# A change to a kernel

A Trainium2 kernel in raw Bass. Each change is traced through the code before it is run; then its result is given, and at the end why.

## The inputs

From the reference program:

~~~python
D_MODEL = 1024
BATCH = 1
SEQ = 256
DEPTH = 2
N_MIXERS = 4
ROPE_THETA = 500000.0
Q_BLOCK = 128
LN_EPS = 1e-5
RMS_EPS = 1e-6
MAX_POS_OFFSET = 4096
DIFF_HEADS = 8
DIFF_HEAD_DIM = 64
FOX_HEADS = 16
FOX_HEAD_DIM = 64
MLA_HEADS = 16
MLA_NOPE = 64
MLA_ROPE = 32
MLA_V = 64
MLA_Q_RANK = 384
MLA_KV_RANK = 256
MOBA_HEADS = 16
MOBA_HEAD_DIM = 64
MOBA_BLOCK = 256
MOBA_TOPK = 3
MOBA_Q_CHUNK = 32
PARTIAL_ROT = 64 // 4
D_FF = 2816
CONV_WIDTH = 3
DEEPNORM_ALPHA = (2 * DEPTH) ** 0.25
DEEPNORM_BETA = (8 * DEPTH) ** -0.25
DEPTH_2 = 1
N_MEM = 256
GRID_W = 64
HY_W = 512
NA_HEADS = 8
NA_HEAD_DIM = 64
NA_W = NA_HEADS * NA_HEAD_DIM
NA_WIN_ROWS = 8
NA_WIN_COLS = 16
SC_W = 512
XA_HEADS = 4
XA_HEAD_DIM = D_MODEL // XA_HEADS
HY_ORDER = 2
HY_EMB = 33
HY_HIDDEN = 64
HY_FAST_DECAY = 0.3
HY_SLOW_DECAY = 1.5
HY_TARGET = 1e-2
N_BRANCH = 3
EPS = 1e-6
PROJ_W = 3 * HY_W + 3 * NA_W + 3 * SC_W + N_BRANCH * D_MODEL
_drawn_inputs = setup_inputs
def setup_inputs(seed=0):
    out = dict(first_inputs(seed))
    for name, value in second_inputs(seed + 1).items():
        if name != "x":
            out[name + "_2"] = value
    return out
def setup_inputs(seed=0):
    import zlib
    import numpy as np
    out = dict(_drawn_inputs(seed))
    spreads = {}
    factors = {'diff_lambda_q1': 4.266,
     'diff_lambda_k1': 3.093,
     'diff_lambda_q2': 54.924,
     'diff_subln_g': 5.667,
     'ffn_conv_b': 5.989,
     'gate_bias_2': 8.0,
     'hy_b1_2': 8.0,
     'hy_b2_2': 8.0,
     'hy_freq_2': 8.0,
     'hy_bias_2': 3.016,
     'na_rpb_2': 22.806}
    for name, (base, spread) in spreads.items():
        noise = np.random.default_rng([zlib.crc32(name.encode()), seed]).standard_normal(out[name].shape)
        drawn = base * np.exp(spread * noise) if base else spread * noise
        out[name] = __import__('jax').numpy.asarray(drawn.astype(out[name].dtype))
    for name, factor in factors.items():
        out[name] = (out[name] * factor).astype(out[name].dtype)
    return out
~~~

## The kernel

This version passes the check below. Parts that the changes do not touch are left out, as marked.

~~~python
import math
from contextlib import ExitStack
import numpy as np
import concourse.bass as bass
from concourse import mybir
F32 = mybir.dt.float32
F32R = mybir.dt.float32r
ALU = mybir.AluOpType
ACT = mybir.ActivationFunctionType
AX = mybir.AxisListType.X
P = 128
S = 256
NT = S // P
D = 1024
KC = D // P
# ... lines 16 to 27 left out
FIRST, _n = {}, 0
for _name, _k in PHASES:
    FIRST[_name] = _n
# ... lines 31 to 33 left out
LOOP = 6
# ... lines 35 to 39 left out
for _name, _k in BANK_STAGES:
    BANK0[_name] = _n
    _n += _k
XKVQ = [("k", 0), ("k", 1), ("k", 2), ("k", 3), ("v", 0), ("q", 0), ("q", 1), ("q", 2), ("v", 1), ("q", 3), ("v", 2), ("v", 3)]
# ... lines 44 to 56 stand in the diff
FILTERS_ALONGSIDE = {1: [("layer", 0)], 3: [("layer", 1)], 5: [("taps", 0, 0)], 6: [("taps", 0, 1)],
                     7: [("spectrum", 0, 0)], 8: [("spectrum", 0, 1), ("taps", 1, 0)], 9: [("taps", 1, 1)],
                     10: [("spectrum", 1, 0)], 11: [("spectrum", 1, 1)]}
def counts_before(stages):
    before, total = {}, {}
    for tag, per_step, steps in stages:
        before[tag] = dict(total)
# ... lines 64 to 74 left out
        out.update(rl=1, p2=2, sq=1, ms=1, ln=1, ov=1)
        out["or"] = 1
    return out
ATT0 = counts_before([("att0", attention_signals("diff"), 8), ("att1", attention_signals("fox"), 8),
                      ("attn", attention_signals("na"), 4), ("attx", attention_signals("xa"), 4)])
# ... lines 80 to 86 stand in the diff
                  ("eps_rms", 1), ("halfpi", 1)]:
    COLS[_name] = (_n, _n + _k)
    _n += _k
NCOLS = _n
ROWS = ["ln1g0", "ln1b0", "ln2g0", "ln2b0", "ln1g1", "ln1b1", "ln2g1", "ln2b1", "ng1", "ng3", "ng5"]
class Unit:
    def __init__(self, g, i=None):
        self.g, self.i = g, i
    def plus(self, k):
        return Unit(self.g + k, self.i)
    def count(self, k=0):
        return self.g + k if self.i is None else self.i * LOOP + (self.g + k)
    @property
    def slot(self):
        return self.g % RAW
    @property
    def loaded(self):
        n = 16 * (self.g // RAW + 1)
        return n if self.i is None else self.i * (16 * LOOP // RAW) + n
def two_blocks_kernel(nc, A):
    ctx = ExitStack()
    with ctx:
        sems = {}
        def sem(name):
            if name not in sems:
                sems[name] = ctx.enter_context(nc.semaphore(name))
            return sems[name]
# ... lines 114 to 119 left out
        def place(name, shape, off, dt=F32):
            return nc.alloc_sbuf_tensor_at(name, shape, dt, offset=off)
        KB = 1024
# ... lines 123 to 125 left out
        x_tok = place("x_tok", [P, NT, D], region(8 * KB))
        scr = region(28 * KB)
        aT_hi = place("aT_hi", [P, KC, S], region(8 * KB), F32R)
        aT_lo = place("aT_lo", [P, KC, S], region(8 * KB), F32R)
        qkv_at = region(24 * KB)
        hysc_at = region(24 * KB)
        yT_at = region(24 * KB)
# ... lines 133 to 136 left out
        def col(name, a=0, b=None):
            lo, hi = COLS[name]
            return cst[:, lo + a:hi if b is None else lo + b]
        ident = col("ident")
        qkv = place("qkv", [P, 8, 768], qkv_at)
        xqkv = place("xqkv", [P, 4, 1536], qkv_at)
        hysc = place("hysc", [P, 24, S], hysc_at)
# ... lines 144 to 150 stand in the diff
        yb_lo = place("yb_lo", [P, 4, S], yT_at + 12 * KB, F32R)
        yc_hi = place("yc_hi", [P, 4, S], yT_at + 16 * KB, F32R)
        yc_lo = place("yc_lo", [P, 4, S], yT_at + 20 * KB, F32R)
        oT_hi = place("oT_hi", [P, KC, S], yT_at, F32R)
        oT_lo = place("oT_lo", [P, KC, S], yT_at + 8 * KB, F32R)
        ox_hi = place("ox_hi", [P, KC, S], hysc_at, F32R)
        ox_lo = place("ox_lo", [P, KC, S], hysc_at + 8 * KB, F32R)
# ... lines 158 to 160 left out
        gmap = place("gmap", [P, D], maps_at)
        bmap = place("bmap", [P, D], maps_at + 4 * KB)
        dft = place("dft", [P, 4, 2, S], maps_at)
        rope_c = place("rope_c", [P, S], small_at)
        rope_s = place("rope_s", [P, S], small_at + KB)
        nrm = place("nrm", [P, NT, D], scr)
# ... lines 167 to 209 left out
        f_min = place("f_min", [16, S], fox_at + 4 * KB)
        f_ones = place("f_ones", [16, S], fox_at + 5 * KB)
        f_cum = place("f_cum", [16, S], fox_at + 6 * KB)
# ... lines 213 to 231 left out
        ps = ctx.enter_context(nc.psum_tensor("ps", [P, 8, 512], F32))
# ... lines 233 to 247 left out
        def next_lo(dve, u):
            if u.g + LO < NUNITS:
                convert_lo(dve, u.plus(LO))
        def run_units(eng, phase, one):
            n, g0 = UNITS[phase], FIRST[phase]
            if n % LOOP == 0 and n > LOOP:
                with eng.Fori(0, n // LOOP) as i:
                    for j in range(LOOP):
                        one(Unit(g0 + j, i), j, i)
            else:
                for j in range(n):
                    one(Unit(g0 + j), j, None)
        def bank(stage, j):
            return j % 2
        def bank_value(stage, j, i=None, body=LOOP, k=0):
            v = BANK0[stage] + j + k
            return v if i is None else i * body + v
        def wait_bank(pe, stage, j, i=None, body=LOOP):
# ... lines 266 to 269 left out
        def t_count(stage, per, k):
            return T_STAGES.index(stage) * per + k
# ... lines 272 to 291 left out
        def _(sp):
# ... lines 293 to 297 left out
            sp.dma_start(x_tok[:, :, :], A["x"].rearrange("(t p) d -> p t d", p=P)).then_inc(sem("x_loaded"), 16)
# ... lines 299 to 313 left out
            for t in range(NT):
                sp.wait_ge(sem("out_ready"), t + 1)
                sp.dma_start(A["out"][t * P:(t + 1) * P, :], x_tok[:, t, :]).then_inc(sem("out_stored"), 16)
            sp.wait_ge(sem("out_stored"), 16 * NT)
        @block.tensor
        def _(pe):
# ... lines 320 to 323 left out
            def transposes(stage, src):
                for b in range(4):
                    if stage == "t_x":
                        pe.wait_ge(sem("x_loaded"), 16)
                    else:
                        pe.wait_ge(sem("src"), 8 * NORMS.index(stage) + 2 * b + 2)
                    for c in range(2):
                        for t in range(NT):
                            k = 2 * b + c
                            mm = pe.transpose(ps[:, 4 + b, c * S + t * P:c * S + t * P + P], src[:, t, k * P:(k + 1) * P],
                                              first_ident[:, :] if stage == "t_x" else ident)
# ... lines 335 to 372 stand in the diff
                    hi = w_hi[u.g % HI][:, :].rearrange("p (k n) -> p k n", k=2)
# ... lines 374 to 395 left out
            def attention(tag, kind, n, unit):
# ... lines 397 to 434 left out
                def values(u):
                    pe.wait_ge(sem("bank_free"), projected(tag, "values", u))
                    if u > 1:
                        pe.wait_ge(sem("att_o_read"), base["o_read"] + u - 1)
# ... lines 439 to 463 left out
                for step, (first, second) in enumerate(ALONGSIDE[tag]):
# ... lines 465 to 468 left out
                    if step >= 2 and kind == "diff":
                        pe.wait_ge(sem("att_sq"), base["sq"] + step - 1)
# ... lines 471 to 476 left out
            def rotate(h):
                pe.wait_ge(sem("bank_free"), projected("att0", "scores", h))
                if h > 0:
                    pe.wait_ge(sem("rot_read"), h)
# ... lines 481 to 496 stand in the diff
            pe.wait_ge(sem("split"), t_count("t_ln1", 4, 4))
            unit = qkv_unit("l1_qkv", None)
# ... lines 499 to 504 left out
            unit(0)
            pe.wait_ge(sem("f_tok"), 1)
# ... lines 507 to 523 stand in the diff
                if layer == 0:
                    pe.wait_ge(sem("hin_loaded"), 16 * 6)
                    pe.wait_ge(sem("split"), t_count("t_r0", 4, 4))
# ... lines 527 to 538 left out
            def spectrum(o, part):
                pe.wait_ge(sem("h_mix"), 4 * (o + 1))
                for f in range(2):
# ... lines 542 to 544 left out
                    for t in range(NT):
                        mm = pe.matmul(ps[:, 6 + f, :], dft[:, part, t, f * P:(f + 1) * P], h_s[:, part, t, :],
                                       start=t == 0, stop=t == NT - 1)
# ... lines 548 to 554 stand in the diff
                (unit_b if j < 4 else unit_a)(Unit(FIRST["naqkv"] + j), "naqkv", j)
            pe.wait_ge(sem("spec_read"), 8)
            for o in range(2):
# ... lines 558 to 561 left out
                for k in range(4):
                    for t in range(NT):
# ... lines 564 to 570 stand in the diff
                        for t in range(NT):
# ... lines 572 to 577 stand in the diff
                    for part in range(2):
                        for f in range(2):
                            mm = pe.matmul(ps[:, 4 + k // 2, (k % 2) * S:(k % 2 + 1) * S],
                                           y_f[:, part, f, k * P:(k + 1) * P], dft[:, 2 + part, f, :],
# ... lines 582 to 594 stand in the diff
                for b in range(2):
# ... lines 596 to 602 left out
            transposes("t_mem", mem_tok)
            pe.wait_ge(sem("merged"), 4)
# ... lines 605 to 620 stand in the diff
        def _(act):
# ... lines 622 to 627 left out
            def gains(stage, g, b=None, hi=aT_hi):
                if b is None:
                    for k in range(KC):
                        act.wait_ge(sem("transposed"), t_count(stage, 4, k // 2 + 1))
# ... lines 632 to 636 left out
                for n, hi_banks in ((0, (0,)), (2, (1, 2, 3))):
                    act.wait_ge(sem("transposed"), t_count(stage, 4, n + 1))
# ... lines 639 to 687 left out
            def attention(tag, kind, n, unit=None):
# ... lines 689 to 702 left out
                def outputs(u):
                    ob = ps[:, 2 + u % 2, :]
                    if kind == "diff":
                        act.wait_ge(sem("att_ms"), base["ms"] + u + 1)
                        act.activation(o_r[:, :], ob[:, S:2 * S], ACT.Ln, bias=col("eps_rms")).then_inc(sem("att_ln"), 1)
                        act.wait_ge(sem("att_ln"), base["ln"] + u + 1)
                        act.activation(o_r[:, :], o_r[:, :], ACT.Exp, scale=-0.5).then_inc(sem("att_or"), 1)
                        act.wait_ge(sem("att_ov"), base["ov"] + u + 1)
# ... lines 711 to 717 left out
                    act.activation(dst, src, ACT.Copy).then_inc(sem("att_o_hi"), 1)
                for step, (first, second) in enumerate(ALONGSIDE[tag]):
# ... lines 720 to 727 left out
                    if step < n:
                        p = step % 2
                        act.wait_ge(sem("att_nb"), base["nb"] + step + 1)
# ... lines 731 to 742 left out
            def plain_unit(phase):
                return lambda j: next_hi(act, Unit(FIRST[phase] + j))
            def unit_squares(u, j, i):
                act.wait_ge(sem("w_used"), u.count(1))
# ... lines 747 to 755 stand in the diff
            act.dma_start(cst[:, :], A["cst"]).then_inc(sem("cst_loaded"), 16)
            for b in range(4):
                act.wait_ge(sem("transposed"), b + 1)
                act.activation(aT_hi[:, 2 * b:2 * b + 2, :].rearrange("p a b -> p (a b)"), ps[:, 4 + b, :], ACT.Copy)\
# ... lines 760 to 766 left out
            act.activation(rope_c[:, :], ang_a[:, :], ACT.Sin, scale=-1.0, bias=col("halfpi")).then_inc(sem("rope"), 1)
# ... lines 768 to 777 left out
            plain_unit("l1_qkv")(0)
            act.wait_ge(sem("f_z"), 1)
            act.activation(f_abs[:, :], f_z[:, :], ACT.Abs).then_inc(sem("f_act"), 1)
            act.wait_ge(sem("f_act"), 1)
# ... lines 782 to 787 stand in the diff
                   .then_inc(sem("fox_c"), 1)
            attention("att1", "fox", 8, plain_unit("l1_qkv"))
# ... lines 790 to 796 stand in the diff
                act.activation(h_x[:, :], h_k[:, :], ACT.Sin).then_inc(sem("h_sin"), 1)
            def spectrum(o, part):
                for f in range(2):
                    act.wait_ge(sem("spec_pe"), 4 * o + 2 * part + f + 1)
                    act.activation(spec[:, o, part, f, :], ps[:, 6 + f, :], ACT.Copy).then_inc(sem("spec_read"), 1)
# ... lines 802 to 806 left out
            for o in range(2):
# ... lines 808 to 810 left out
                for j in range(3 * o, 3 * o + 3):
                    plain_unit("naqkv")(j)
            def gate_unit(j):
                plain_unit("gates")(j)
# ... lines 815 to 820 stand in the diff
                act.activation(junk[t][:, :], mem_tok[:, t, :], ACT.Square, accum_out=mx[0][:, t:t + 1]).then_inc(sem("sq_mem"), 1)
# ... lines 822 to 826 left out
            gains("t_mem", col("memg"), hi=memT_hi)
            act.wait_ge(sem("sq_mem"), 2)
            follow("wout", unit_squares)
# ... lines 830 to 843 stand in the diff
                if t == 0:
# ... lines 845 to 851 left out
        def _(dve):
# ... lines 853 to 856 left out
            def link(ins):
                chain[0] += 1
                ins.then_inc(sem("dve_chain"), 1)
# ... lines 860 to 875 stand in the diff
                for t in range(NT):
# ... lines 877 to 885 left out
            def rotate(h):
# ... lines 887 to 889 left out
                dve.tensor_tensor(rot_t[:, :, :], ps[:, 7, :].rearrange("p (a s) -> p a s", a=2),
                                  rope_s[:, None, :].to_broadcast([P, 2, S]), ALU.mult).then_inc(sem("rot_read"), 1)
# ... lines 892 to 894 left out
                dve.tensor_tensor(both, both, rot_t[:, :, :], ALU.add).then_inc(sem("rot_add"), 1)
            def lows(stage, lo=aT_lo, hi=aT_hi, g=None, offset=None):
                def whole(b):
                    dve.wait_ge(sem("transposed"), t_count(stage, 4, b + 1))
# ... lines 899 to 902 left out
                for b in range(4):
                    if offset is not None and b % 2 == 0:
                        whole(b + 1)
                    dve.wait_ge(sem("split_hi"), t_count(stage, 8, 2 * b + 2))
                    both = slice(2 * b, 2 * b + 2)
                    if offset is not None:
                        dve.tensor_tensor(lo[:, both, :], vT[:, both, :], hi[:, both, :], ALU.subtract).then_inc(sem("split"), 1)
                    elif g is None:
                        dve.tensor_tensor(lo[:, both, :], ps[:, 4 + b, :].rearrange("p (c s) -> p c s", c=2), hi[:, both, :],
                                          ALU.subtract).then_inc(sem("split"), 1)
                    else:
# ... lines 914 to 916 left out
                        mm.then_inc(sem("split"), 1)
            def attention(tag, kind, n, unit):
# ... lines 919 to 925 left out
                def maxima(u):
# ... lines 927 to 929 left out
                    for m in range(maps):
# ... lines 931 to 933 left out
                        for t in range(NT):
# ... lines 935 to 938 left out
                            else:
                                add = col("cmask")[:, c0:c0 + n_k] if kind == "diff" else mc[p][:, m, c0:c0 + n_k]
# ... lines 941 to 976 left out
                            dve.wait_ge(sem("att_o_read"), base["o_read"] + u)
                        stt(o_v[:, :], ob[:, 0:S], sub_g[:, 0:1], o_r[:, :], ALU.mult, ALU.mult).then_inc(sem("att_ov"), 1)
# ... lines 979 to 981 left out
                    dve.wait_ge(sem("att_o_hi"), base["o_hi"] + u + 1)
# ... lines 983 to 985 left out
                           .then_inc(sem("att_o_read"), 1)
                    else:
                        dve.tensor_tensor(out_lo[:, u, :], src, out_hi[:, u, :], ALU.subtract).then_inc(sem("att_o_read"), 1)
# ... lines 989 to 1031 left out
                        mm.then_inc(sem("src"), 1)
# ... lines 1033 to 1054 left out
            def ffn(phase, tag, second=False):
# ... lines 1056 to 1058 left out
                def iteration(u, k, i=None, third=True):
# ... lines 1060 to 1088 left out
                    else:
# ... lines 1090 to 1099 left out
                        stt(f_t[:, :, :], f_t[:, :, :], 1.0, f_a[q][:, :, :], ALU.add, ALU.mult).then_inc(sem("bank_free"), 1)
                        dve.wait_ge(sem("bank_free"), bank_value(phase, 2 * k + 1, i, body=4))
# ... lines 1102 to 1122 left out
            dve.wait_ge(sem("cst_loaded"), 16)
# ... lines 1124 to 1131 left out
            unit = unit_with("l0_qkv", qkv_out("l0_qkv"))
# ... lines 1133 to 1136 left out
            dve.tensor_scalar(sub_g[:, :], col("subg"), 1.0 - LAMBDA_INIT, None, ALU.mult).then_inc(sem("lam_ready"), 1)
# ... lines 1138 to 1145 left out
            lows("t_ln0", g=col("ln1g")[:, 0:8], offset=col("ln1b")[:, 0:8])
            ffn("ffn0", "f0")
            dve.wait_ge(sem("x_new1"), 2)
# ... lines 1149 to 1154 stand in the diff
                              f_b[:, None, :].to_broadcast([P, NT, 16]), ALU.add).then_inc(sem("f_tok"), 1)
            unit(0)
# ... lines 1157 to 1170 stand in the diff
            layer_norm("ln2", (sem("bank_free"), BANK0["ffn1"]))
            lows("t_ln2", g=col("ln1g")[:, 8:16], offset=col("ln1b")[:, 8:16])
            ffn("ffn1", "f1")
# ... lines 1174 to 1179 stand in the diff
            def filter_layer(layer):
                dve.wait_ge(sem("h_pe"), layer + 1)
                link(dve.tensor_scalar(h_a[:, :], ps[0:64, 4 + layer, 0:S], col("hb1" if layer == 0 else "hb2")[0:64, :],
# ... lines 1183 to 1186 left out
            def filter_taps(o, t):
# ... lines 1188 to 1195 left out
                dve.tensor_tensor(h_s[:, 0, t, :], h_t[:, :], h_u[:, :], ALU.add).then_inc(sem("h_mix"), 1)
                dve.tensor_tensor(h_s[:, 1, t, :], h_t[:, :], h_u[:, :], ALU.subtract).then_inc(sem("h_mix"), 1)
            def hysc_out(j, i):
                dve.tensor_copy(hysc[:, 2 * j:2 * j + 2, :], ps[:, bank("hysc", j), :].rearrange("p (c s) -> p c s", c=2))\
                   .then_inc(sem("bank_free"), 1)
            unit = unit_with("hysc", hysc_out)
# ... lines 1202 to 1214 left out
            unit = unit_with("naqkv", na_out)
            dve.wait_ge(sem("spec_read"), 8)
# ... lines 1217 to 1223 stand in the diff
                    kr, ki = spec[:, o, 0, f, :], spec[:, o, 1, f, :]
                    if f == 0 and o == 1:
# ... lines 1226 to 1229 left out
                    link(dve.tensor_tensor(y_f[:, 1, f, :], zr, ki, ALU.mult))
                    link(dve.tensor_tensor(y_t[:, :], zi, kr, ALU.mult))
                    mm = dve.tensor_tensor(y_f[:, 1, f, :], y_f[:, 1, f, :], y_t[:, :], ALU.add)
# ... lines 1233 to 1238 stand in the diff
                    mm = stt(cv[0][:, k, :], src[:, k, :], col("hyb")[:, 4 * o + k:4 * o + k + 1],
                             ps[:, 4 + k // 2, (k % 2) * S:(k % 2 + 1) * S], ALU.mult, ALU.add)
                link(mm)
                if o == 0:
                    dve.tensor_tensor(z_s[:, :, :], cv[0][:, :, :], hysc[:, 4:8, :], ALU.mult).then_inc(sem("z_ready"), 1)
                    dve.wait_ge(sem("z_ready"), 1)
                    unit(2)
                else:
                    dve.tensor_tensor(cv[1][:, :, :], cv[0][:, :, :], hysc[:, 8:12, :], ALU.mult).then_inc(sem("ya"), 1)
                    dve.wait_ge(sem("ya"), 1)
# ... lines 1249 to 1261 stand in the diff
                for b in range(2):
                    if b == 0:
# ... lines 1264 to 1270 left out
                    if br == 0:
                        stt(acc, g, 1.0, src, ALU.add, ALU.mult).then_inc(sem("bank_free"), 1)
                    else:
                        stt(m_t[:, :, :], g, 1.0, src, ALU.add, ALU.mult).then_inc(sem("bank_free"), 1)
# ... lines 1275 to 1287 left out
                       .then_inc(sem("src"), 1)
# ... lines 1289 to 1293 left out
            dve.wait_ge(sem("maps_loaded"), 16 * 9)
            follow("wout", scaled)
            post_norm("p0", "x_res0", 4, (sem("bank_free"), BANK0["xkvq"]))
            def x_out(j, i):
                what, head = XKVQ[j]
                at_ = {"q": 0, "k": 512, "v": 1024}[what]
                dve.tensor_copy(xqkv[:, head, at_:at_ + 512], ps[:, bank("xkvq", j), :]).then_inc(sem("bank_free"), 1)
            unit = unit_with("xkvq", x_out)
# ... lines 1302 to 1308 left out
            dve.wait_ge(sem("maps_loaded"), 16 * 10)
            ss_before[0] = 8
            follow("xo", scaled)
            post_norm("p1", "x_res1", 4, (sem("bank_free"), BANK0["ffn2"]))
# ... lines 1313 to 1315 left out
            dve.wait_ge(sem("maps_loaded"), 16 * 11)
            for t in range(NT):
                for h in range(2):
                    dve.wait_ge(sem("ss"), 16 + 2 * t + h + 1)
                    cs = slice(h * 512, (h + 1) * 512)
                    dve.tensor_tensor(nrm[:, t, cs], ps[:, 4 + 2 * t + h, :], gmap[:, cs], ALU.mult).then_inc(sem("acc_read"), 1)
            post_norm("p2", "out_ready", 2, (sem("acc_read"), 2 + 4))
        @block.gpsimd
        def _(pool):
            chain = [0]
            def link(ins):
                chain[0] += 1
                ins.then_inc(sem("pool_chain"), 1)
                pool.wait_ge(sem("pool_chain"), chain[0])
            def load_map(dst, row):
                r = ROWS.index(row)
                pool.dma_start(dst[:, :], A["rows"][r:r + 1, :].to_broadcast([P, D])).then_inc(sem("maps_loaded"), 16)
# ... lines 1333 to 1336 left out
            def layer_norm(tag, n, maps, nxt):
                pool.wait_ge(sem("mv"), n)
                inverse_root(tag, mv[:, :, 1], 1e-5)
# ... lines 1340 to 1348 stand in the diff
                base = ATT0["att1"]
# ... lines 1350 to 1355 left out
                        pool.tensor_tensor(mc[p][:, m, 0:P], col("cmask")[:, 0:P], c[:, 0:P], ALU.add)
                        mm = pool.tensor_tensor(mc[p][:, m, P:384], col("cmask")[:, P:384], c, ALU.add)
# ... lines 1358 to 1370 left out
                    pool.tensor_tensor(b4, b4, col("namask")[:, None, :].to_broadcast([P, 4, S]), ALU.add)\
                        .then_inc(sem("mask_ready"), 1)
            link(pool.memset(mhalf[:, :], -0.5))
            pool.dma_start(fw[:, :, :], A["fw"]).then_inc(sem("fw_loaded"), 16)
            pool.dma_start(f_b[:, :], A["fb"].to_broadcast([P, 16])).then_inc(sem("fw_loaded"), 16)
            pool.dma_start(pos_i[:, :], A["positions"].to_broadcast([P, S])).then_inc(sem("pos_loaded"), 16)
            pool.dma_start(lam_in[:, :, :].rearrange("p a b -> p (a b)"), A["lam"].to_broadcast([P, 256]))\
# ... lines 1378 to 1383 stand in the diff
                pool.wait_ge(sem("rot_done"), h + 1)
                both = qkv[:, h, 0:512].rearrange("p (a s) -> p a s", a=2)
                pool.tensor_tensor(both, both, rope_c[:, None, :].to_broadcast([P, 2, S]), ALU.mult).then_inc(sem("rot_cos"), 1)
# ... lines 1387 to 1397 left out
            pool.wait_ge(sem("att_o"), ATT0["att1"]["o"] + 8)
            for dst, src in ((hw1, "hw1"), (hw2, "hw2"), (hw3, "hw3")):
                pool.dma_start(dst[:, :], A[src]).then_inc(sem("hin_loaded"), 16)
            layer_norm("ln2", 3, 6, ["ln2g1", "ln2b1"])
            layer_norm("ln3", 4, 8, [])
            pool.wait_ge(sem("w_used"), FIRST["ffn1"])
            pool.dma_start(decay[:, :, :, :], A["decay"]).then_inc(sem("hin_loaded"), 16)
            pool.dma_start(dft[:, :, :, :], A["dft"]).then_inc(sem("hin_loaded"), 16)
            pool.wait_ge(sem("w_used"), FIRST["hysc"])
            pool.dma_start(zembT[:, :], A["zembT"]).then_inc(sem("hin_loaded"), 16)
# ... lines 1408 to 1421 left out
            for n in range(3):
                pool.wait_ge(sem("bank_free"), BANK0["hysc"] + 2 * (n + 1))
                short(4 * n, "hyw", 4 * n, hysc, cv).then_inc(sem("hy_conv"), 1)
# ... lines 1425 to 1431 left out
            pool.tensor_copy(yc_hi[:, :, :], hysc[:, 16:20, :]).then_inc(sem("yc_split"), 1)
            pool.wait_ge(sem("yc_split"), 1)
            pool.tensor_tensor(yc_lo[:, :, :], hysc[:, 16:20, :], yc_hi[:, :, :], ALU.subtract).then_inc(sem("yc_split"), 1)
# ... lines 1435 to 1437 left out
            pool.wait_ge(sem("att_o"), ATT0["attn"]["o"] + 4)
            pool.dma_start(mem_tok[:, :, :], A["mem"].rearrange("(t p) d -> p t d", p=P)).then_inc(sem("mem_loaded"), 16)
# ... lines 1440 to 1443 left out
            pool.wait_ge(sem("x_res0"), 2)
# ... lines 1445 to 1449 left out
            pool.wait_ge(sem("x_res1"), 2)
# ... lines 1451 to 1467 left out
def ffn_units(w_in, w_out):
# ... lines 1469 to 1473 left out
    return np.stack(seq + [down[FI - 1]])
def branch_units(w):
# ... lines 1476 to 1483 stand in the diff
            rot[base + j, base + 8 + j] = -1
            rot[base + 8 + j, base + j] = 1
    out["rotT"] = rot.T
# ... lines 1487 to 1491 left out
    out["namask"] = np.tile(win, (2, 4))
# ... lines 1493 to 1500 left out
def fourier():
    j, q = np.arange(S)[:, None], np.arange(S)[None, :] + 0.5
    th = 2 * np.pi * j * q / (2 * S)
    m = [np.cos(th), -np.sin(th), np.cos(th).T / S, -np.sin(th).T / S]
    return np.stack([x.reshape(2, P, S).transpose(1, 0, 2) for x in m], 1).astype(np.float32)
# ... lines 1506 to 1519 left out
def kernel(**a):
# ... lines 1521 to 1525 left out
    hy, na, sc, ga = w_in[:, :1536], w_in[:, 1536:3072], w_in[:, 3072:4608], w_in[:, 4608:]
# ... lines 1527 to 1535 left out
    con.update(ln1g=cols_of(a["ln1_g"]), ln1b=cols_of(a["ln1_b"]), ln2g=cols_of(a["ln2_g"]), ln2b=cols_of(a["ln2_b"]),
               ng=cols_of(a["norm_gains_2"][0]), memg=cols_of(a["mem_norm_2"][0]),
               hyw=a["hy_short_w_2"][0].reshape(3, 12, P).transpose(2, 1, 0).reshape(P, 36),
               hyb=cols_of(a["hy_bias_2"][0]), scw=a["sc_conv_w_2"][0].reshape(3, 4, P).transpose(2, 1, 0).reshape(P, 12),
               gateb=cols_of(a["gate_bias_2"][0]), subg=cols_of(a["diff_subln_g"][0]))
# ... lines 1541 to 1545 left out
    for name, src in (("hb1", a["hy_b1_2"][0]), ("hb2", a["hy_b2_2"][0]), ("hf1", a["hy_freq_2"][0, 0]),
                      ("hf2", a["hy_freq_2"][0, 1])):
# ... lines 1548 to 1553 left out
    arrays = {
        "x": a["x"][0], "positions": a["positions"].reshape(1, S), "mem": a["mem_2"][0], "wstream": stream, "cst": cst,
        "rows": rows,
        "lam": np.concatenate([a["diff_lambda_q1"], a["diff_lambda_k1"], a["diff_lambda_q2"], a["diff_lambda_k2"]], 1),
# ... lines 1558 to 1564 stand in the diff
    A = {k: nc.dram_tensor("in_" + k, x.shape, _mybir.dt.from_np(x.dtype), kind="ExternalInput").ap()
         for k, x in arrays.items()}
    A["narep"] = nc.dram_tensor("narep", (64, arrays["rpb"].shape[1]), F32, kind="Internal").ap()
    A["nabias"] = nc.dram_tensor("nabias", (8, S, S), F32, kind="Internal").ap()
    A["out"] = nc.dram_tensor("out_0", (S, D), F32, kind="ExternalOutput").ap()
# ... lines 1570 to 1572 left out
~~~

## The check

Each version is built for the chip and then run in the instruction-level simulator with its race detector on. The run must end, and the outputs must be finite and agree with the reference within bounds. A version can fail by a data race, a semaphore race, a deadlock, NaN or inf, wrong values, a read of memory that it has not written, or a refusal by the build. The simulator fills memory that was never written with NaN and refuses most reads of bytes that still belong to an earlier tile. The race detector takes semaphore waits and drains, with what follows from them, as order. Queue order serves between TensorE's matmuls and transposes, except in the row-tile case below; on another engine it does not order a compute instruction's write after an earlier compute instruction's read, whatever the distance. It also counts as data races, when nothing orders them, two engines on one PSUM bank and 32-partition quadrant, reads included; two matmuls from different row tiles of one tiling mode into one bank and quadrant; and two Pool instructions in which different Q7 cores both read or both write the same 16 partitions, the cores being counted from each operand's start partition. A wait on an engine's compute instruction covers its earlier compute instructions. Most reads of SBUF or PSUM bytes last written under another tensor's name are refused, padding included.

## Change 1, to the kernel above

~~~diff
--- before.py
+++ after.py
@@ -44,13 +44,13 @@
 NORMS = ["t_ln0", "t_ln1", "t_ln2", "ln3", "t_r0", "t_mem", "t_r1", "t_r2"]
 LN_STAGES = ["t_ln0", "t_ln1", "t_ln2"]
 T_STAGES = ["t_x", "t_ln0", "t_ln1", "t_ln2", "t_r0", "t_mem", "t_r1", "t_r2"]
-QKV_HEADS = [[[("u", 1)], [("r", 1), ("u", 2)]], [[("u", 3)], [("u", 4), ("r", 2)]], [[("u", 5)], [("r", 3)]],
-             [[("u", 6)], [("u", 7), ("r", 4)]], [[("u", 8)], [("r", 5)]], [[("u", 9)], [("r", 6)]],
+QKV_HEADS = [[[("u", 1)], [("r", 1), ("u", 2)]], [[("u", 3)], [("r", 2), ("u", 4)]], [[("r", 3), ("u", 5)], []],
+             [[("u", 6)], [("r", 4), ("u", 7)]], [[("r", 5), ("u", 8)], []], [[("u", 9)], [("r", 6)]],
              [[("u", 10)], [("r", 7)]], [[("u", 11)], []], [[], []], [[], []]]
 ALONGSIDE = {
     "att0": QKV_HEADS,
-    "att1": [[[x for x in part if x[0] == "u"] for part in step] for step in QKV_HEADS],
-    "attn": [[[("u", 0)], [("u", 1), ("u", 2)]], [[("u", 3)], [("u", 4), ("u", 5)]], [[("u", 6)], [("u", 7)]],
+    "att1": [[[x for x in part if x[0] == "u" and x[1] > 1] for part in step] for step in QKV_HEADS],
+    "attn": [[[("u", 1)], [("u", 2)]], [[("u", 3)], [("u", 4), ("u", 5)]], [[("u", 6)], [("u", 7)]],
              [[("u", 8)], [("u", 9)]], [[("u", 10)], [("u", 11)]], [[], []]],
     "attx": [[[("u", 6)], []], [[("u", 7)], [("u", 8)]], [[("u", 9)], [("u", 10)]], [[("u", 11)], []], [[], []], [[], []]],
 }
@@ -80,7 +80,7 @@
 FFN0 = counts_before([("f0", dict(fa=2, fc=4, ft=1, fh=1, h=1), FI), ("f1", dict(fa=2, fc=4, ft=1, fh=1, h=1), FI),
                       ("f2", dict(fa=2, fb=2, fc=4, fe=4, fs=1, fm=1, ft=1, fd=1, fh=1, h=1), FI)])
 COLS, _n = {}, 0
-for _name, _k in [("ident", P), ("rotT", P), ("mean", P), ("cmask", 384), ("namask", 256), ("ones16", P), ("eye16", 16),
+for _name, _k in [("ident", P), ("rotT", P), ("mean", P), ("cmask", 384), ("namask", 256),
                   ("ln1g", 16), ("ln1b", 16), ("ln2g", 16), ("ln2b", 16), ("ng", 48), ("memg", 8),
                   ("conv0", FI * 8), ("conv1", FI * 8), ("conv2", FI * 12), ("hyw", 36), ("hyb", 8), ("scw", 12),
                   ("gateb", 24), ("hb1", 1), ("hb2", 1), ("hf1", 1), ("hf2", 1), ("invf", 1), ("subg", 1),
@@ -144,7 +144,7 @@
         gates = place("gates", [P, 24, S], hysc_at)
         mem_tok = place("mem_tok", [P, NT, D], qkv_at)
         fox_c = place("fox_c", [P, 16, S], hysc_at)
-        fox_d = place("fox_d", [16, 16, S], yT_at)
+        head_row = place("head_row", [16, 16, P], yT_at)
         ya_hi = place("ya_hi", [P, 4, S], yT_at, F32R)
         ya_lo = place("ya_lo", [P, 4, S], yT_at + 4 * KB, F32R)
         yb_hi = place("yb_hi", [P, 4, S], yT_at + 8 * KB, F32R)
@@ -335,38 +335,45 @@
                     mm.then_inc(sem("transposed"), 1)
             def three_ways(hi, lo):
                 return (hi[:, :].rearrange("p (k n) -> p k n", k=KC), lo[:, :].rearrange("p (k n) -> p k n", k=KC))
-            def fresh_chunk(t_stage, k):
-                if t_stage and k % 2 == 0:
-                    pe.wait_ge(sem("split"), t_count(t_stage, 4, k // 2 + 1))
-            def unit_b(u, stage, j, i=None, a=(aT_hi, aT_lo), t_stage=None, body=LOOP):
+            def split_of(stage):
+                def wait(k):
+                    if k % 2 == 0:
+                        pe.wait_ge(sem("split"), t_count(stage, 4, k // 2 + 1))
+                return wait
+            def heads_of(tag, chunks):
+                def wait(k):
+                    if k % chunks == 0:
+                        pe.wait_ge(sem("att_o_read"), ATT0[tag]["o_read"] + k // chunks + 1)
+                return wait
+            def unit_b(u, stage, j, i=None, a=(aT_hi, aT_lo), fresh=None, body=LOOP):
                 pe.wait_ge(sem("lo_ready"), u.count(1))
                 wait_bank(pe, stage, j, i, body)
                 hi, lo = three_ways(w_hi[u.g % HI], w_lo[u.g % LO])
                 for c in range(2):
                     for k in range(KC):
-                        if c == 0:
-                            fresh_chunk(t_stage, k)
+                        if c == 0 and fresh:
+                            fresh(k)
                         mm = three(ps[:, bank(stage, j), c * S:(c + 1) * S], hi[:, k, c * P:(c + 1) * P],
                                    lo[:, k, c * P:(c + 1) * P], a[0][:, k, :], a[1][:, k, :], k == 0, k == KC - 1)
                 mm.then_inc(sem("w_used"), 1)
-            def unit_a(u, stage, j, i=None, a=(aT_hi, aT_lo), t_stage=None, body=LOOP):
+            def unit_a(u, stage, j, i=None, a=(aT_hi, aT_lo), fresh=None, body=LOOP):
                 pe.wait_ge(sem("lo_ready"), u.count(1))
                 wait_bank(pe, stage, j, i, body)
                 hi, lo = three_ways(w_hi[u.g % HI], w_lo[u.g % LO])
                 for t in range(NT):
                     for k in range(KC):
-                        if t == 0:
-                            fresh_chunk(t_stage, k)
+                        if t == 0 and fresh:
+                            fresh(k)
                         mm = three(ps[:, bank(stage, j), t * S:(t + 1) * S], a[0][:, k, t * P:(t + 1) * P],
                                    a[1][:, k, t * P:(t + 1) * P], hi[:, k, :], lo[:, k, :], k == 0, k == KC - 1)
                 mm.then_inc(sem("w_used"), 1)
-            def units(stage, unit, a=(aT_hi, aT_lo), t_stage=None):
-                run_units(pe, stage, lambda u, j, i: unit(u, stage, j, i, a, t_stage if j == 0 else None))
+            def units(stage, unit, a=(aT_hi, aT_lo), fresh=None):
+                run_units(pe, stage, lambda u, j, i: unit(u, stage, j, i, a, fresh if j == 0 else None))
             def ffn(stage, tag, t_stage):
                 g0 = FIRST[stage]
                 def up(u, k, i=None):
                     for j in range(2):
-                        unit_b(u.plus(j), stage, 2 * k + j, i, t_stage=t_stage if k + j == 0 else None, body=4)
+                        unit_b(u.plus(j), stage, 2 * k + j, i, fresh=split_of(t_stage) if k + j == 0 else None, body=4)
                 def down(u, k, first=False, last=False, i=None):
                     pe.wait_ge(sem("lo_ready"), u.count(1))
                     pe.wait_ge(sem("ffn_h"), FFN0[tag]["h"] + (i * 2 if i is not None else 0) + k + 1)
@@ -481,16 +488,15 @@
                 pe.matmul(ps[:, 7, :], col("rotT"), qkv[:, h, 0:512], start=True, stop=True).then_inc(sem("rot_done"), 1)
             def qkv_unit(stage, t_stage):
                 return lambda j: (unit_a if j % 3 == 2 else unit_b)(Unit(FIRST[stage] + j), stage, j,
-                                                                    t_stage=t_stage if j == 0 else None)
+                                                                    fresh=split_of(t_stage) if t_stage and j == 0 else None)
             pe.wait_ge(sem("ident_loaded"), 16)
             transposes("t_x", x_tok)
-            pe.wait_ge(sem("cst_loaded"), 16)
             unit = qkv_unit("l0_qkv", "t_x")
             unit(0)
+            pe.wait_ge(sem("cst_loaded"), 16)
             rotate(0)
             attention("att0", "diff", 8, unit)
-            pe.wait_ge(sem("att_o_read"), ATT0["att0"]["o_read"] + 8)
-            units("l0_wo", unit_a, (oT_hi, oT_lo))
+            units("l0_wo", unit_a, (oT_hi, oT_lo), heads_of("att0", 1))
             transposes("t_ln0", nrm)
             ffn("ffn0", "f0", "t_ln0")
             transposes("t_ln1", nrm)
@@ -507,17 +513,18 @@
             for t in range(NT):
                 mm = pe.transpose(ps[0:16, 5, t * P:(t + 1) * P], f_tok[:, t, :], ident)
             mm.then_inc(sem("f_done"), 1)
-            pe.wait_ge(sem("fox_d"), 1)
+            unit(1)
+            pe.wait_ge(sem("head_row"), 16)
+            pe.wait_ge(sem("f_cum"), 1)
             for j in range(8):
                 if j >= 4:
                     pe.wait_ge(sem("fox_c"), j - 3)
-                pe.matmul(ps[:, 4 + j % 4, :], col("ones16")[0:16, :],
-                          fox_d[:, 2 * j:2 * j + 2, :].rearrange("p a b -> p (a b)"), start=True, stop=True)\
-                  .then_inc(sem("fox_pe"), 1)
+                for m in range(2):
+                    mm = pe.matmul(ps[:, 4 + j % 4, m * S:(m + 1) * S], head_row[:, 2 * j + m, :], f_cum[:, :], start=True, stop=True)
+                mm.then_inc(sem("fox_pe"), 1)
             pe.wait_ge(sem("fox_c"), 8)
             attention("att1", "fox", 8, unit)
-            pe.wait_ge(sem("att_o_read"), ATT0["att1"]["o_read"] + 8)
-            units("l1_wo", unit_a, (oT_hi, oT_lo))
+            units("l1_wo", unit_a, (oT_hi, oT_lo), heads_of("att1", 1))
             transposes("t_ln2", nrm)
             ffn("ffn1", "f1", "t_ln2")
             def filter_layer(layer):
@@ -548,7 +555,7 @@
                     mm.then_inc(sem("spec_pe"), 1)
             transposes("t_r0", nrm)
             for j in range(12):
-                unit_b(Unit(FIRST["hysc"] + j), "hysc", j, t_stage="t_r0" if j == 0 else None)
+                unit_b(Unit(FIRST["hysc"] + j), "hysc", j, fresh=split_of("t_r0") if j == 0 else None)
                 for what, *args in FILTERS_ALONGSIDE.get(j, []):
                     {"layer": filter_layer, "taps": filter_taps, "spectrum": spectrum}[what](*args)
             def naqkv_unit(j):
@@ -564,7 +571,6 @@
                         src = (z_s if o else hysc)[:, k, t * P:(t + 1) * P]
                         mm = pe.transpose(ps[:, 4 + t, k * P:(k + 1) * P], src, ident)
                 mm.then_inc(sem("zt_pe"), 1)
-                naqkv_unit(3 * o)
                 pe.wait_ge(sem("z_tok"), 2 * (o + 1))
                 for part in range(2):
                     for f in range(2):
@@ -572,6 +578,7 @@
                             mm = pe.matmul(ps[:, 4 + 2 * part + f, :], dft[:, part, t, f * P:(f + 1) * P], z_tok[:, t, :],
                                            start=t == 0, stop=t == NT - 1)
                 mm.then_inc(sem("zf_pe"), 1)
+                naqkv_unit(3 * o)
                 naqkv_unit(3 * o + 1)
                 pe.wait_ge(sem("y_f"), o + 1)
                 for k in range(4):
@@ -582,13 +589,16 @@
                                            start=part + f == 0, stop=part + f == 2)
                 mm.then_inc(sem("yt_pe"), 1)
                 naqkv_unit(3 * o + 2)
+            gate_unit = lambda j: unit_b(Unit(FIRST["gates"] + j), "gates", j)
+            gate_unit(0)
             pe.wait_ge(sem("ya"), 1)
-            attention("attn", "na", 4, lambda j: unit_b(Unit(FIRST["gates"] + j), "gates", j))
-            pe.wait_ge(sem("att_o_read"), ATT0["attn"]["o_read"] + 4)
+            attention("attn", "na", 4, gate_unit)
             pe.wait_ge(sem("yc_split"), 2)
             for j in range(6):
                 u, half, br = Unit(FIRST["branch"] + j), j // 3, j % 3
                 a_hi, a_lo = [(ya_hi, ya_lo), (yb_hi, yb_lo), (yc_hi, yc_lo)][br]
+                if j == 1:
+                    pe.wait_ge(sem("att_o_read"), ATT0["attn"]["o_read"] + 4)
                 pe.wait_ge(sem("lo_ready"), u.count(1))
                 hi = w_hi[u.g % HI][:, :].rearrange("p (k n) -> p k n", k=4)
                 lo = w_lo[u.g % LO][:, :].rearrange("p (k n) -> p k n", k=4)
@@ -605,16 +615,15 @@
             units("wout", unit_a)
             def x_unit(j):
                 what, head = XKVQ[j]
-                t_stage = {("k", 0): "t_mem", ("q", 0): "t_r1"}.get((what, head))
-                (unit_a if what == "v" else unit_b)(Unit(FIRST["xkvq"] + j), "xkvq", j, t_stage=t_stage,
+                fresh = {("k", 0): split_of("t_mem"), ("q", 0): split_of("t_r1")}.get((what, head))
+                (unit_a if what == "v" else unit_b)(Unit(FIRST["xkvq"] + j), "xkvq", j, fresh=fresh,
                                                     a=(aT_hi, aT_lo) if what == "q" else (memT_hi, memT_lo))
             for j in range(5):
                 x_unit(j)
             transposes("t_r1", nrm)
             x_unit(5)
             attention("attx", "xa", 4, x_unit)
-            pe.wait_ge(sem("att_o_read"), ATT0["attx"]["o_read"] + 4)
-            units("xo", unit_a, (ox_hi, ox_lo))
+            units("xo", unit_a, (ox_hi, ox_lo), heads_of("attx", 2))
             transposes("t_r2", nrm)
             ffn("ffn2", "f2", "t_r2")
         @block.scalar
@@ -747,9 +756,9 @@
                 for t in range(NT):
                     act.activation(junk[t][:, j * S:(j + 1) * S], ps[:, j % 2, t * S:(t + 1) * S], ACT.Square,
                                    accum_out=ssum[:, t, j:j + 1]).then_inc(sem("ss"), 1)
-            def row_squares(tag, src, need, value):
+            def row_squares(tag, src, ready):
                 for t in range(NT):
-                    act.wait_ge(sem(need), value + t)
+                    act.wait_ge(sem(ready[-1 if len(ready) == 1 else t]), t + 1 if len(ready) == 1 else 1)
                     act.activation(junk[t][:, :], src[:, t, :], ACT.Square, accum_out=ssq[:, t:t + 1])\
                        .then_inc(sem("sq_" + tag), 1)
             act.dma_start(first_ident[:, :], A["cst"][:, 0:P]).then_inc(sem("ident_loaded"), 16)
@@ -782,6 +791,7 @@
             act.activation(f_abs[:, :], f_abs[:, :], ACT.Exp, scale=-1.0).then_inc(sem("f_act"), 1)
             act.wait_ge(sem("f_act"), 2)
             act.activation(f_abs[:, :], f_abs[:, :], ACT.Ln, bias=1.0).then_inc(sem("f_act"), 1)
+            plain_unit("l1_qkv")(1)
             for j in range(8):
                 act.wait_ge(sem("fox_pe"), j + 1)
                 act.activation(fox_c[:, 2 * j:2 * j + 2, :].rearrange("p a b -> p (a b)"), ps[:, 4 + j % 4, :], ACT.Copy)\
@@ -790,7 +800,7 @@
             follow("l1_wo")
             gains("t_ln2", col("ln1g")[:, 8:16], col("ln1b")[:, 8:16])
             ffn("ffn1", "f1")
-            row_squares("r0", x_tok, "x_new4", 1)
+            row_squares("r0", x_tok, ["x_new4_dve", "x_new4"])
             gains("t_r0", col("ng")[:, 0:8])
             def filter_sine(layer):
                 act.wait_ge(sem("h_red"), layer + 1)
@@ -815,6 +825,7 @@
                 act.wait_ge(sem("bank_free"), bank_value("gates", j, k=1))
                 g = gates[:, 2 * j:2 * j + 2, :]
                 act.activation(g, g, ACT.Tanh, scale=0.5).then_inc(sem("gate_t"), 1)
+            gate_unit(0)
             attention("attn", "na", 4, gate_unit)
             act.wait_ge(sem("mem_loaded"), 16)
             for t in range(NT):
@@ -830,14 +841,14 @@
             for j in range(4):
                 plain_unit("xkvq")(j)
             act.wait_ge(sem("ss"), 8)
-            row_squares("r1", x_tok, "x_res0", 1)
+            row_squares("r1", x_tok, ["x_res0"])
             plain_unit("xkvq")(4)
             gains("t_r1", col("ng")[:, 16:24])
             plain_unit("xkvq")(5)
             attention("attx", "xa", 4, plain_unit("xkvq"))
             follow("xo", unit_squares)
             act.wait_ge(sem("ss"), 16)
-            row_squares("r2", x_tok, "x_res1", 1)
+            row_squares("r2", x_tok, ["x_res1"])
             gains("t_r2", col("ng")[:, 32:40])
             ffn("ffn2", "f2", second=True)
             for t in range(NT):
@@ -860,16 +871,16 @@
                 dve.wait_ge(sem("dve_chain"), chain[0])
             def follow(phase, evacuate):
                 def one(u, j, i):
-                    next_lo(dve, u)
                     dve.wait_ge(sem("w_used"), u.count(1))
                     evacuate(j, i)
+                    next_lo(dve, u)
                 run_units(dve, phase, one)
             def unit_with(phase, evacuate):
                 def unit(j):
                     u = Unit(FIRST[phase] + j)
-                    next_lo(dve, u)
                     dve.wait_ge(sem("w_used"), u.count(1))
                     evacuate(j, None)
+                    next_lo(dve, u)
                 return unit
             def v_out(phase, j, pair):
                 src = ps[:, bank(phase, j), :].rearrange("p (t h d) -> p t h d", t=NT, h=2)
@@ -1149,6 +1160,7 @@
             residual_ffn(0)
             layer_norm("ln1", (sem("acc_read"), 1))
             lows("t_ln1", g=col("ln2g")[:, 0:8], offset=col("ln2b")[:, 0:8])
+            link(dve.memset(f_ones[:, :], 1.0))
             unit = unit_with("l1_qkv", qkv_out("l1_qkv"))
             dve.wait_ge(sem("f_done"), 1)
             dve.tensor_tensor(f_tok[:, :, :], ps[:, 4, 0:32].rearrange("p (t h) -> p t h", t=NT),
@@ -1157,14 +1169,11 @@
             dve.wait_ge(sem("f_done"), 2)
             dve.tensor_copy(f_z[:, :], ps[0:16, 5, 0:S]).then_inc(sem("f_z"), 1)
             dve.tensor_scalar(f_min[:, :], ps[0:16, 5, 0:S], 0.0, None, ALU.min).then_inc(sem("f_min"), 1)
-            link(dve.memset(f_ones[:, :], 1.0))
             dve.wait_ge(sem("f_min"), 1)
             dve.wait_ge(sem("f_act"), 3)
             link(dve.tensor_tensor(f_min[:, :], f_min[:, :], f_abs[:, :], ALU.subtract))
-            link(dve.tensor_tensor_scan(f_cum[:, :], f_ones[:, :], f_min[:, :], 0.0, ALU.mult, ALU.add))
-            link(dve.tensor_scalar(f_cum[:, :], f_cum[:, :], -8.0, None, ALU.mult))
-            dve.tensor_tensor(fox_d[:, :, :], f_cum[:, None, :].to_broadcast([16, 16, S]),
-                              col("eye16")[0:16, :, None].to_broadcast([16, 16, S]), ALU.mult).then_inc(sem("fox_d"), 1)
+            dve.tensor_tensor_scan(f_cum[:, :], f_ones[:, :], f_min[:, :], 0.0, ALU.mult, ALU.add).then_inc(sem("f_cum"), 1)
+            unit(1)
             attention("att1", "fox", 8, unit)
             dve.wait_ge(sem("x_new2"), 2)
             follow("l1_wo", residual)
@@ -1174,6 +1183,10 @@
             dve.wait_ge(sem("x_new3"), 2)
             residual_ffn(1)
             layer_norm("ln3", (sem("acc_read"), 2))
+            dve.wait_ge(sem("maps_loaded"), 16 * 8)
+            dve.wait_ge(sem("src"), 8 * 4)
+            link(dve.tensor_tensor(x_tok[:, 0, :], nrm[:, 0, :], gmap[:, :], ALU.mult))
+            dve.tensor_tensor(x_tok[:, 0, :], x_tok[:, 0, :], bmap[:, :], ALU.add).then_inc(sem("x_new4_dve"), 1)
             pre_norm("r0")
             lows("t_r0", g=col("ng")[:, 0:8])
             dve.wait_ge(sem("hin_loaded"), 16 * 6)
@@ -1217,7 +1230,6 @@
             dve.wait_ge(sem("hy_conv"), 3)
             for o in range(2):
                 src = z_s if o else hysc
-                unit(3 * o)
                 dve.wait_ge(sem("zf_pe"), o + 1)
                 for f in range(2):
                     zr, zi = ps[:, 4 + f, :], ps[:, 6 + f, :]
@@ -1233,6 +1245,7 @@
                     if f == 0:
                         link(mm)
                 mm.then_inc(sem("y_f"), 1)
+                unit(3 * o)
                 unit(3 * o + 1)
                 dve.wait_ge(sem("yt_pe"), o + 1)
                 for k in range(4):
@@ -1249,13 +1262,16 @@
                     link(dve.tensor_copy(ya_hi[:, :, :], cv[1][:, :, :]))
                     link(dve.tensor_tensor(ya_lo[:, :, :], cv[1][:, :, :], ya_hi[:, :, :], ALU.subtract))
             unit(5)
-            dve.wait_ge(sem("yc_split"), 2)
             def gates_out(j, i):
+                if j == 6:
+                    dve.wait_ge(sem("yc_split"), 2)
                 c = slice(2 * j, 2 * j + 2)
                 dve.tensor_tensor(gates[:, c, :], ps[:, bank("gates", j), :].rearrange("p (c s) -> p c s", c=2),
                                   col("gateb")[:, c][:, :, None].to_broadcast([P, 2, S]), ALU.add)\
                    .then_inc(sem("bank_free"), 1)
-            attention("attn", "na", 4, unit_with("gates", gates_out))
+            unit = unit_with("gates", gates_out)
+            unit(0)
+            attention("attn", "na", 4, unit)
             dve.wait_ge(sem("gate_t"), 12)
             for j in range(6):
                 u, half, br = Unit(FIRST["branch"] + j), j // 3, j % 3
@@ -1340,9 +1356,13 @@
                 pool.wait_ge(sem("maps_loaded"), 16 * maps)
                 pool.wait_ge(sem("src"), 8 * n)
                 for t in range(NT):
+                    if n == 4 and t == 0:
+                        continue
                     link(pool.tensor_tensor(x_tok[:, t, :], nrm[:, t, :], gmap[:, :], ALU.mult))
                     pool.tensor_tensor(x_tok[:, t, :], x_tok[:, t, :], bmap[:, :], ALU.add).then_inc(sem(f"x_new{n}"), 1)
-                pool.wait_ge(sem(f"x_new{n}"), 2)
+                pool.wait_ge(sem(f"x_new{n}"), 2 if n < 4 else 1)
+                if n == 4:
+                    pool.wait_ge(sem("x_new4_dve"), 1)
                 for dst, row in zip((gmap, bmap), nxt):
                     load_map(dst, row)
             def fox_masks():
@@ -1378,6 +1398,7 @@
                 .then_inc(sem("lam_loaded"), 16)
             load_map(gmap, "ln1g0")
             load_map(bmap, "ln1b0")
+            pool.dma_start(head_row[:, :, :], A["head_row"]).then_inc(sem("head_row"), 16)
             pool.dma_start(A["narep"], A["rpb"].to_broadcast([64, A["rpb"].shape[1]])).then_inc(sem("narep"), 16)
             pool.wait_ge(sem("rope"), 3)
             for h in range(8):
@@ -1476,8 +1497,7 @@
     return w.reshape(3, 4, P, 2, 512).transpose(3, 0, 2, 1, 4).reshape(6, P, UNIT)
 def constants():
     f = np.float32
-    out = {"ident": np.eye(P, dtype=f), "mean": np.full((P, P), 1 / P, f), "ones16": np.ones((P, P), f),
-           "eye16": np.eye(P, 16, dtype=f)}
+    out = {"ident": np.eye(P, dtype=f), "mean": np.full((P, P), 1 / P, f),}
     rot = np.zeros((P, P), f)
     for base in (0, 64):
         for j in range(8):
@@ -1558,7 +1578,7 @@
         "fw": fox[:, 3072:].reshape(KC, P, 16).transpose(1, 0, 2), "fb": a["fox_b_f"],
         "rpb": np.pad(a["na_rpb_2"][0][:, 4:11], ((0, 0), (0, 0), (48, 48))).reshape(1, -1),
         "zembT": zembT, "hw1": a["hy_w1_2"][0], "hw2": a["hy_w2_2"][0], "hw3": a["hy_w3_2"][0], "decay": decay,
-        "dft": fourier(),
+        "dft": fourier(), "head_row": np.repeat(-8 * np.eye(16, dtype=np.float32)[:, :, None], P, 2),
     }
     arrays = {k: np.ascontiguousarray(x) for k, x in arrays.items()}
     nc = _bacc.Bacc("TRN2", target_bir_lowering=False, num_devices=1)
~~~

### Trace

1. Hunks in order.
- The schedules `QKV_HEADS` and `attn` are reordered. `att1` loses unit 1 and `attn` loses unit 0.
- `COLS` drops `ones16` and `eye16`.
- `fox_d` [16,16,S] at `yT_at` becomes `head_row` [16,16,P] at `yT_at`.
- `t_stage` becomes a `fresh` callable: `split_of` waits on `split`, `heads_of` on `att_o_read`. The whole-attention waits before `l0_wo`, `l1_wo` and `xo` go.
- The `cst_loaded` wait moves behind `unit(0)`.
- Fox broadcast: PE runs `unit(1)`, waits for `head_row` 16 and `f_cum` 1, then issues two matmuls per bank (4 to 7).
- `naqkv_unit(3 * o)` moves behind `zf_pe`. Gate unit 0 moves ahead of `attn`. The branch wait moves to j == 1.
- ACT: `row_squares` takes semaphore names; `unit(1)` and `gate_unit(0)` are added.
- DVE: `next_lo` follows the evacuation. `f_ones` is set earlier. `f_cum` gets a semaphore. The t=0 half of the `ln3` map comes to DVE with `x_new4_dve`. The `yc_split` wait moves to gate unit 6.
- Pool: skips t=0 for n == 4 and loads `head_row` in the prologue.
- Host: `constants` loses two arrays, and `head_row` is -8 times the identity, repeated over P.

2. Schedules. In `att1`, the filter `x[1] > 1` drops unit 1 from step 0. PE calls `unit(1)` after `f_done`, ACT calls `plain_unit("l1_qkv")(1)` before the `fox_c` copies, and DVE calls `unit(1)` after the scan. Units 2 to 11 remain once each. In `attn`, unit 0 is called ahead on PE, ACT and DVE, and the list holds 1 to 11. Counts agree.

3. `COLS`. The two names were read only by the old fox matmul and the old DVE product, both removed. `NCOLS` follows the table. No stale offset is seen.

4. `heads_of("att0", 1)`: k=0 waits for base+1 and k=7 for base+8. For `attx`, chunks=2: k=0 waits base+1, k=6 base+4. `units` passes `fresh` only for j == 0, and that unit's first half walks k from 0 to 7, so later halves are covered. This closes.

5. `cst_loaded` moves after PE's `unit(0)`. `transposes("t_x", ...)` uses `first_ident`, and unit 0 reads only weights and `aT`. The wait still precedes `rotate(0)`, whose matmul reads `rotT`.

6. Fox arithmetic. Output partition p of map 2j+m receives the sum over k of head_row[k, 2j+m, p] * f_cum[k, s], which is -8 * f_cum[2j+m, s]. Operands are fp32 with K=16, M=128, N=256, and two halves fill one 2 KiB bank. The second `start=True` clears written-bits in the bank, but each half is a single matmul, so nothing accumulates afterwards. Legal and right, given intact operands. `f_cum` is finished before its wait, through `then_inc(sem("f_cum"), 1)`.

7. Who writes `head_row`? One line: `pool.dma_start(head_row[:, :, :], A["head_row"]).then_inc(sem("head_row"), 16)`, in Pool's prologue after the `ln1b0` map and before the rope work. Its extent is 16*128*4 = 8192 bytes on partitions 0 to 15, at `yT_at` to `yT_at` + 8 KiB.
Who else holds those bytes? `oT_hi = place("oT_hi", [P, KC, S], yT_at, F32R)` has 8*256*4 = 8192 bytes per partition at the same offset, on all 128 partitions. The overlap is exact.

8. When is `oT_hi` written? `units("l0_wo", unit_a, (oT_hi, oT_lo), heads_of("att0", 1))` reads it as the product of `att0`, so the eight `att0` outputs fill it: ACT's `act.activation(dst, src, ACT.Copy).then_inc(sem("att_o_hi"), 1)` writes each high part. The definition of `dst` is left out, but `l0_wo` consumes all eight chunks of `oT_hi` during layer 0, so they must be written there. Chunk u covers bytes 1024u to 1024u+1023, which is `head_row` maps 2u and 2u+1.
So prologue DMA, then layer-0 attention over the same bytes, then the layer-1 read `head_row[:, 2 * j + m, :]`. The old `fox_d` was produced by DVE after `l0_wo`, so that sharing was sound; the new load is earlier than the other owner.

9. Is the DMA ordered before ACT's first write to `oT_hi`? The only wait on the new semaphore is PE's `pe.wait_ge(sem("head_row"), 16)`, behind `f_done` in layer 1, after all of `att0`. No wait on it stands in front of `att0`. Could Pool's following work carry the order? Pool goes on to `pool.wait_ge(sem("rope"), 3)` and the `rot_cos` products, which show only that the DMA was issued. The Trainium skill's DMA page says that what orders a DMA's data is its completion semaphore at the full count, and that nothing orders DMAs across the engines, so an earlier transfer on the Pool queue cannot stand in, and no later one is waited for before `att0`'s outputs. Result: a write from the DMA and a write from ACT to partitions 0 to 15, unordered.

10. And if the DMA lands early, as it would in practice? The bytes at the fox matmul are then layer-0 attention outputs written under `oT_hi`, and the read through `head_row` is refused. No second load exists, since the semaphore is waited at 16 and only one line increments it in the diff. Both faults are unavoidable; the unordered write pair comes up at `att0` unit 0, the foreign read only in layer 1.

11. Remaining places. `x_tok[:, 0, :]` on DVE waits for `maps_loaded` 16*8 and `src` 32, links the product, and signals `x_new4_dve`; Pool's `x_new4` then reaches 1, and `row_squares` waits for 1 on each name, so r0 is consistent. `next_lo` later on DVE still precedes use through `lo_ready`. The moved `naqkv` units keep one order on PE and DVE. Gate units 0 to 5 write `gates` chunks 0 to 11, and unit 6 starts at chunk 12 behind `yc_split`; the producers of chunks 12 to 23 are partly left out.

12. Weighing: the arithmetic and the schedules hold, but `head_row` occupies the memory of `oT_hi` across layer 0. Met first is the pair of unordered writes, DMA against ACT, which holds on every schedule because no semaphore joins them. The refused stale read follows later. The forecast is a data race, with the stale read as the next most likely report.

Verdict before the run: it fails with a data race (chance of passing: 3 in 100).

### Result

The version failed with a data race.

~~~text
RaceCondition: Single-core race (core 0)
WRITE(oT_hi_75) without proper synchronization with prior op WRITE(head_row_68) that updates head_row to 16, but this WRITE only waited on head_row >= 0. The prior op is SDMA packets on SWDGE queue 0 (qPoolDynamic) engines 0,1,2,3,4,5,6,7,8,9,10,11,12,13,14,15 (#6 on engine 0).
Prior Instruction I-11651 :  PL DMACopy out=[dt.float32@head_row_68_set:[[2048, 16], [1, 2048]]] in=[dt.float32@in_head_row_set:[[2048, 16], [1, 2048]]] queue=qPoolDynamic mode=Copy oob_is_err=True cce_op=AluOpType.bypass single_packet=False ant_dge_precooked=False  update:S[head_row]+=16
Current Instruction I-8112 : ACT Activation wait:S[att_ov]>=1 out=[dt.float32r@oT_hi_75_set:[[2048, 128], [1, 256]]] in=[dt.float32@o_v_112_set:[[256, 128], [1, 256]], 0, 1, 0] func=ActivationFunctionType.Copy  update:S[att_o_hi]++1
~~~

## Trying a fix

Step 9 found this: prologue DMA I-11651 writes head_row_68, and ACT's I-8112 writes oT_hi_75 over it, having waited for head_row >= 0. The load must follow layer 0's use of yT_at, as fox_d did; ACT's f_z wait supplies that point.

~~~diff
--- before.py
+++ after.py
@@ -787,4 +787,5 @@
             plain_unit("l1_qkv")(0)
             act.wait_ge(sem("f_z"), 1)
+            act.dma_start(head_row[:, :, :], A["head_row"]).then_inc(sem("head_row"), 16)
             act.activation(f_abs[:, :], f_z[:, :], ACT.Abs).then_inc(sem("f_act"), 1)
             act.wait_ge(sem("f_act"), 1)
@@ -1399,5 +1400,4 @@
             load_map(gmap, "ln1g0")
             load_map(bmap, "ln1b0")
-            pool.dma_start(head_row[:, :, :], A["head_row"]).then_inc(sem("head_row"), 16)
             pool.dma_start(A["narep"], A["rpb"].to_broadcast([64, A["rpb"].shape[1]])).then_inc(sem("narep"), 16)
             pool.wait_ge(sem("rope"), 3)
~~~

`f_z` follows `f_done` 2, hence every `l0_wo` matmul and layer-0 write of `oT_hi`. PE then waits for the full 16, and ACT's next `oT_hi` writes follow `fox_pe` 8, so both sides are ordered. The semaphore still rises once, and no memory is added. The risk left is a second fault in the change's other moves, such as the earlier `f_ones` or the split `ln3` map, whose neighbours are partly left out. Chance of passing: 81 in 100.

The patched version passed the check.

The run confirms the order from `f_z` to the load, from the full 16 to the matmuls, and the rest of the change as it stands together; no hunk was tested alone, and the patched version was not run on a chip. The patch cures the fault and gives up the prologue load. The cause's "must follow layer 0's use" holds only while `head_row` stays at `yT_at`; bytes free over that span would serve too.

## Why change 1 failed

The rule, from the message and the Trainium skill's DMA page: a DMA's write is ordered by its completion semaphore at the full count, so a path from that wait orders another owner's access to the bytes, and so does being ordered before the DMA is issued, as in the patch. Before the change DVE wrote `fox_d` after `f_done` 2, behind all of `l0_wo`.

A chip would in all likelihood be harmed. If the load lands before ACT's writes, as is likely, layer 1 multiplies `f_cum` by attention output. If it lands between them and the reads of `l0_wo`, it corrupts `oT_hi` (chip: not run).

The trace in hindsight. The forecast was right. Steps 7 to 9 decided it. Step 10's "Both faults are unavoidable" is too wide: the run ended with the data race, and on a chip the foreign read needs the load to land before ACT's writes; landing after them, the damage would fall on `l0_wo`, if its reads were still to come. Step 12's "The refused stale read follows later" repeats the error. That second fault was not run, and the patched version lacks it, since the load now comes after layer 0's writes of `oT_hi`. Step 8 inferred `dst` from its consumer, with the defining lines left out; the message confirms `oT_hi`. Step 11's "the producers of chunks 12 to 23 are partly left out" does not hold for `gates`: the printed `gates_out` writes those chunks in units 6 to 11. What is partly left out is the work on `hysc`, which has the same bytes; the patched version keeps those lines.

To carry over. When a value computed just before use becomes a constant loaded by DMA at the start, list every tensor placed on those bytes. Each one's writes and compute reads must either be ordered before the DMA is issued or stand behind a wait or an explicit drain that shows it complete, and none may write the bytes between the load and its last read.
